# A change to a kernel

A Trainium2 kernel in raw Bass. Each change is traced through the code before it is run; then its result is given, and at the end why.

## The inputs

From the reference program:

~~~python
D_MODEL = 1024
BATCH = 1
SEQ = 256
DEPTH = 1
DEC_BATCH = 8
DEC_SEQ = 4
PAST_LEN = 2048
PAGE_SIZE = 128
D_MIX = D_MODEL
D_RET = D_MIX // 2
D_MOBA = D_MIX - D_RET
RET_HEADS = 4
RET_DK = D_RET // RET_HEADS
RET_DV = D_RET // RET_HEADS
RET_CHUNK = 128
MOBA_HEADS = 8
MOBA_HD = D_MOBA // MOBA_HEADS
MOBA_BLOCK = 256
MOBA_TOPK = 3
MOBA_Q_BLOCK = 64
N_EXPERTS = 32
TOP_K = 4
D_FF = D_MODEL
SWIGLU_LIMIT = 7.0
SWIGLU_ALPHA = 1.702
ROPE_BASE = 10000.0
EPS = 1e-5
D_IN = 4 * D_RET + 3 * D_MOBA
SPLIT_POINTS = (D_RET, 2 * D_RET, 3 * D_RET, 4 * D_RET, 4 * D_RET + D_MOBA, 4 * D_RET + 2 * D_MOBA)
NEG = -1e30
kernel_name = 'hymba_retention_moba_moe_step'
_drawn_inputs = setup_inputs
def setup_inputs(seed: int = 0) -> dict:
    key = jax.random.key(seed)
    ks = jax.random.split(key, 18)
    f32 = jnp.float32
    n_pages = PAST_LEN // PAGE_SIZE
    n_used = DEC_BATCH * n_pages
    n_phys = n_used + n_used // 4
    def nrm(k, shape, s):
        return jax.random.normal(k, shape, f32) * s
    return {
        'x_prompt': nrm(ks[0], (BATCH, SEQ, D_MODEL), 1.0),
        'x_sample': nrm(ks[1], (DEC_BATCH, DEC_SEQ, D_MODEL), 1.0),
        'cache_k': nrm(ks[2], (DEPTH, n_phys, PAGE_SIZE, MOBA_HEADS, MOBA_HD), 1.0),
        'cache_v': nrm(ks[3], (DEPTH, n_phys, PAGE_SIZE, MOBA_HEADS, MOBA_HD), 1.0),
        'state_ret': nrm(ks[4], (DEPTH, DEC_BATCH, RET_HEADS, RET_DK, RET_DV), 0.3),
        'page_table': jax.random.permutation(ks[5], n_phys)[:n_used].reshape(DEC_BATCH, n_pages).astype(jnp.int32),
        'norm1_g': 1.0 + nrm(ks[6], (DEPTH, D_MODEL), 0.02),
        'w_in': nrm(ks[7], (DEPTH, D_MODEL, D_IN), D_MODEL ** -0.5),
        'ret_norm_g': 1.0 + nrm(ks[8], (DEPTH, D_RET), 0.02),
        'w_out': nrm(ks[9], (DEPTH, D_MIX, D_MODEL), D_MIX ** -0.5),
        'norm2_g': 1.0 + nrm(ks[10], (DEPTH, D_MODEL), 0.02),
        'router_w': nrm(ks[11], (DEPTH, D_MODEL, N_EXPERTS), D_MODEL ** -0.5),
        'router_b': nrm(ks[12], (DEPTH, N_EXPERTS), 0.01),
        'w_gate_up': nrm(ks[13], (DEPTH, N_EXPERTS, D_MODEL, 2 * D_FF), D_MODEL ** -0.5),
        'b_gate_up': nrm(ks[14], (DEPTH, N_EXPERTS, 2 * D_FF), 0.01),
        'w_down': nrm(ks[15], (DEPTH, N_EXPERTS, D_FF, D_MODEL), D_FF ** -0.5),
        'b_down': nrm(ks[16], (DEPTH, N_EXPERTS, D_MODEL), 0.01),
        'final_norm_g': 1.0 + nrm(ks[17], (D_MODEL,), 0.02),
    }
def setup_inputs(seed=0):
    import zlib
    import numpy as np
    out = dict(_drawn_inputs(seed))
    spreads = {}
    factors = {'b_gate_up': 8.0, 'b_down': 8.0, 'final_norm_g': 2.853}
    for name, (base, spread) in spreads.items():
        noise = np.random.default_rng([zlib.crc32(name.encode()), seed]).standard_normal(out[name].shape)
        drawn = base * np.exp(spread * noise) if base else spread * noise
        out[name] = __import__('jax').numpy.asarray(drawn.astype(out[name].dtype))
    for name, factor in factors.items():
        out[name] = (out[name] * factor).astype(out[name].dtype)
    return out
~~~

## The kernel

This version passes the check below. Parts that the changes do not touch are left out, as marked.

~~~python
from contextlib import ExitStack
import numpy as np
import concourse.bass as bass
from concourse import mybir
F32 = mybir.dt.float32
I32 = mybir.dt.int32
U32 = mybir.dt.uint32
ALU = mybir.AluOpType
ACT = mybir.ActivationFunctionType
AXX = mybir.AxisListType.X
P = 128
D = 1024
KC = D // P
LP = 256
NS = 32
SEQS = 8
PAGES = 16
TILES = 3
TOK = LP + NS
COLS = (P, P, NS)
E = 32
F2 = 2048
SLOTS = 64
PAIRS = E // 2
ROUNDS = -(-TOK // SLOTS)
# ... lines 26 to 37 left out
RH = 4
# ... lines 39 to 49 left out
def shape_constants():
    parts = []
    def put(name, a):
        full = np.zeros((P, a.shape[1]), np.float32)
        full[: a.shape[0]] = a
        parts.append((name, full))
    put("ident", np.eye(P))
    put("eps", np.full((P, 1), EPS))
    put("lane", np.stack([np.arange(P) % 32, np.arange(P) % 16], 1))
    put("page", 16.0 * (np.arange(P)[:, None] // 16 == np.arange(8)[None]))
    half = 64
    inv = (np.float32(10000.0) ** (-np.arange(half, dtype=np.float32) / half)).astype(np.float32)
    pos = [np.arange(P), P + np.arange(P), PAGES * P + np.arange(NS) % 4]
    ang = [(p.astype(np.float32)[:, None] * inv[None]).astype(np.float32) for p in pos]
    for name, f in (("cos", np.cos), ("sin", np.sin)):
        t = np.zeros((P, TILES * half), np.float32)
        for n, a in enumerate(ang):
            t[: len(a), n * half:(n + 1) * half] = f(a.astype(np.float64))
        put(name, t)
    lg = np.log1p(-np.exp2(-5.0 - np.arange(RH)))
    n = np.arange(P)
    rel = n[None, :] - n[:, None]
    decay = [np.where(rel >= 0, np.exp(np.maximum(rel, 0) * g), 0.0) * KSCALE for g in lg]
    put("decay", np.concatenate(decay, 1))
    seq, step = np.arange(NS) // 4, np.arange(NS) % 4
    same = seq[:, None] == seq[None, :]
    srel = step[None, :] - step[:, None]
    put("decay_s", np.concatenate(
        [np.where(same & (srel >= 0), np.exp(np.maximum(srel, 0) * g), 0.0) * KSCALE for g in lg], 1))
    qd = np.zeros((P, TILES * RH))
    kd = np.zeros((P, TILES * RH))
    for t in range(TILES):
        m, chunk = (n, P) if t < 2 else (step, 4)
        qd[: len(m), t * RH:(t + 1) * RH] = np.exp((m[:, None] + 1.0) * lg)
        kd[: len(m), t * RH:(t + 1) * RH] = np.exp((chunk - 1.0 - m[:, None]) * lg) * KSCALE
    put("q_dec", qd)
    put("k_dec", kd)
    put("causal", np.where(n[None, :] <= n[:, None], 0.0, NEG))
    own = np.full((P, 2, NS), NEG)
    for g in range(2):
        for r in range(P):
# ... lines 91 to 97 stand in the diff
    put("valid", valid)
    put("expert", np.tile(np.eye(E), (P // E, 1)))
    first_late = sum(a.shape[1] for _, a in parts)
    put("iota", np.tile(np.arange(ROUNDS * SLOTS, dtype=np.float32), (P, 1)))
    put("earlier", np.triu(np.ones((P, P)), 1))
    put("ones", np.ones((P, P)))
    table, at = {"late": (first_late, 0)}, 0
# ... lines 105 to 107 left out
    return table, np.ascontiguousarray(np.concatenate([a for _, a in parts], 1))
class Ring:
    def __init__(self, banks, full, empty):
        self.banks, self.full, self.empty, self.n, self.base = banks, full, empty, 0, 0
    def bank(self):
        return self.banks[self.n % 2]
# ... lines 114 to 116 left out
    def filled(self, instruction):
        instruction.then_inc(self.full, 1)
        self.n += 1
        return self.n
    def wait_full(self, eng):
        eng.wait_ge(self.full, self.base + (self.n + 1))
    def emptied(self, instruction):
        instruction.then_inc(self.empty, 1)
        self.n += 1
        return self.n
# ... lines 127 to 131 left out
def build_kernel(nc, t, table, outs):
    with ExitStack() as ctx:
# ... lines 134 to 139 left out
        psum = ctx.enter_context(nc.psum_tensor("psum", [P, 8, 512], F32))
# ... lines 141 to 149 left out
        DN = 16384
# ... lines 151 to 158 left out
        z_rv = at(DN + 5376, TILES, 512)
# ... lines 160 to 163 left out
        def const(name):
            a, n = table[name]
            return consts[:, a:a + n]
        ident = const("ident")
# ... lines 168 to 176 left out
        page_all = at(cur, SEQS * PAGES).bitcast(I32)
        cur += SEQS * PAGES
        v_rows = at(cur, 2 * SEQS).bitcast(U32); cur += 2 * SEQS
# ... lines 180 to 186 left out
        def kt_sb(u):
            return at(KT_AT[u % 4], 4 * 512)
        def qk_heads(c):
            both = at(Q + 2304 + 128 * c, 2, 512)[:, :, 0:160].rearrange("p g (u r) -> p g u r", u=2)
            return both[:, :, :, 0:64].rearrange("p g u (w x) -> p g u w x", w=2)
        HT = cur; cur += 2304
        h_t = at(HT, KC, TOK)
        Z = cur; cur += 4608
        z = at(Z, 3, TILES, 512)
        rot_q = at(Z, TILES, RH, P)
        rot_k = at(Z + TILES * 512, TILES, RH, P)
        ret_o, sig_g = rot_q, rot_k
        k_dec = at(Z + 2 * TILES * 512, TILES, RH, P)
        mv_s = at(cur, 512); cur += 512
        SR = cur; cur += 4096
# ... lines 202 to 211 left out
        v_pages = at(MX + D + 288, 2 * SEQS, 8)
        v_first = at(MX + D + 416, 2 * SEQS)
        turn_1 = at(MX, TILES, RH, 64)
        q_t32 = at(SR, P)
# ... lines 216 to 238 left out
        v_blk = at(DN, SEQS, P)
# ... lines 240 to 284 left out
        before = at(RW + 154, 2, 64)
# ... lines 286 to 294 left out
        iota, earlier = late_const("iota"), late_const("earlier")
# ... lines 296 to 309 left out
        BLOCKS = [4, 5, 6, 0, 1, 2, 3]
        SLOT = [0, 1, 2, 0, 1, 2, 0]
        late_in, st2_stored = sem("late_in"), sem("st2_stored")
        consts_in, tables_in, gains_in, pages_in, router_in, block0_half = map(sem, (
# ... lines 314 to 319 left out
        k_rows_ready, k_trans, k_scored = map(sem, ("k_rows_ready", "k_trans", "k_scored"))
        qt_ready, qk_zero, qk_ready, q_own_ready, o_recip = map(sem, (
            "qt_ready", "qk_zero", "qk_ready", "q_own_ready", "o_recip"))
        state_in, y_in, y_s_in, fg_in, bias_in = map(sem, ("state_in", "y_in", "y_s_in", "fg_in", "bias_in"))
        a_full, a_empty, d_full, d_empty = map(sem, ("a_full", "a_empty", "d_full", "d_empty"))
        act_step, dve_step, pool_step = map(sem, ("act_step", "dve_step", "pool_step"))
        zeroed = sem("zeroed")
        x_rms, x_rstd, x_scaled = map(sem, ("x_rms", "x_rstd", "x_scaled"))
        own_full, own_ready = sem("own_full"), sem("own_ready")
        s_evac = sem("s_evac")
        soft_bias, probs_ready, own_probs = map(sem, ("soft_bias", "probs_ready", "own_probs"))
        v_used = sem("v_used")
# ... lines 332 to 339 stand in the diff
            "wo_full", "y_zero", "y_ready", "y_std", "y_rstd", "hn_ready"))
        lg_full, d4_ready, e4_ready, gates_ready, rank_full = map(sem, (
            "lg_full", "d4_ready", "e4_ready", "gates_ready", "rank_full"))
        gt_full, rank_ready, moe_zero = map(sem, ("gt_full", "rank_ready", "moe_zero"))
        over_ready, work_ready = sem("over_ready"), sem("work_ready")
        wt_in = [sem(f"wt_in{i}") for i in range(RING)]
        w_used, u_read, esel_ready, hn_copied, quarters_ready = map(sem, (
            "w_used", "u_read", "esel_ready", "hn_copied", "quarters_ready"))
        glu_ready, sigm_ready, a_ready, at_full, at_ready, out_ready = map(sem, (
            "glu_ready", "sigm_ready", "a_ready", "at_full", "at_ready", "out_ready"))
        comb_full, comb_added, sgt_full, sgt_ready = map(sem, (
            "comb_full", "comb_added", "sgt_full", "sgt_ready"))
        lin_ready, selg_eq, qdm_zero = sem("lin_ready"), sem("selg_eq"), sem("qdm_zero")
        sel_ready, selg_ready, xt_full, xt_high, xt_ready = map(sem, (
# ... lines 354 to 356 left out
        rw_ready, lg_part, lg_copied, xt_first = map(sem, ("rw_ready", "lg_part", "lg_copied", "xt_first"))
        sq_ready, f_rstd, yo_ready, stored = map(sem, ("sq_ready", "f_rstd", "yo_ready", "stored"))
        y_placed, out_half, final_full, sq_quarters, first_out, last_out, sides_ready = map(sem, (
            "y_placed", "out_half", "final_full", "sq_quarters", "first_out", "last_out", "sides_ready"))
        piece_in = [sem(f"piece_in{i}") for i in range(5)]
        mark = {}
# ... lines 363 to 373 left out
        assert 2 * sum(map(len, K_AT.values())) == K_UNITS
        @block.tensor
        def _(pe):
# ... lines 377 to 391 left out
            def stay_awake(bank, times):
                for _ in range(times):
                    mm(psum[:, bank, :].rearrange("p (a b) -> p a b", a=4), ident,
                       ident.unsqueeze(1).broadcast_to([P, 4, P]), start=True, stop=True)
# ... lines 396 to 426 left out
            def k_unit(u):
                g, n = u // PAGES, u % PAGES
                bank = (4, 6)[u // 4 % 2]
                pe.wait_ge(k_trans, u + 1)
                if u == 0:
                    pe.wait_ge(qk_ready, 1)
                if u % 4 == 0 and u >= 8:
                    pe.wait_ge(s_evac, u // 4 - 1)
                kt = kt_sb(u).rearrange("p (e t) -> p e t", e=16)
                for x in range(4):
                    for c in range(4):
# ... lines 438 to 519 left out
            def value_set(n):
                seq, half = n // 2, n % 2
                g, s = seq // 4, seq % 4
                bank = 6 + seq % 2
                if half == 0:
                    if seq == 0:
                        pe.wait_ge(s_evac, 8)
                    elif seq >= 2:
                        pe.wait_ge(o_evac[seq % 2], seq // 2)
# ... lines 529 to 615 left out
            pe.wait_ge(rot_done, 2)
# ... lines 617 to 625 left out
            pe.wait_ge(qdec_ready, 1)
# ... lines 627 to 641 left out
            pe.wait_ge(kdec_ready, 1)
# ... lines 643 to 666 left out
            def retention_output(tile):
                A.wait_empty(pe)
                for h in range(RH):
                    o = psum[:, A.bank(), h * P:(h + 1) * P]
                    last = mm(o, sc_p[:, tile, h, :], z_rv[:, tile, h * P:(h + 1) * P],
# ... lines 672 to 676 left out
            def sample_retention_output():
                A.wait_empty(pe)
                o = [psum[NS * h:NS * (h + 1), A.bank(), 0:P] for h in range(RH)]
                for h in range(RH):
                    mm(o[h], sc_s[0:NS, h, :], z_rv[0:NS, 2, h * P:(h + 1) * P],
                       start=True, stop=False, skip_group_check=True)
                for s in range(SEQS):
                    for h in range(RH):
                        last = mm(o[h], qdm_flat[:, h, NS * s:NS * (s + 1)], state[:, s, h, :],
                                  start=False, stop=s == SEQS - 1, skip_group_check=True)
                A.filled(last)
            pe.wait_ge(d_empty, sc[2])
            pe.wait_ge(state_in, 16)
            sample_retention_output()
            pe.wait_ge(a_empty, n_st1)
# ... lines 692 to 721 stand in the diff
            for tile, ring in ((0, A), (1, V), (2, A)):
                r = COLS[tile]
                ret_mix.append((ring, transposes(ring, [tmp[0:r, tile, c, :] for c in range(4)], r)))
            mark["ret_mix"] = [(r.full, n) for r, n in ret_mix]
# ... lines 726 to 733 left out
            def logits_sum(tile):
                w = COLS[tile]
                mm(psum[0:w, LOGITS[tile], E * tile:E * (tile + 1)], lg_t[:, H2[tile]:H2[tile] + w], const("expert"),
# ... lines 737 to 739 left out
            def stay_busy(columns):
                mm(psum[:, 1, 0:columns].rearrange("p (a b) -> p a b", b=64), ident,
                   ident[:, 0:64].unsqueeze(1).broadcast_to([P, columns // 64, 64]), start=True, stop=True)
# ... lines 743 to 799 left out
            def gather(n, kk, first=False):
                pe.wait_ge(sel_ready, n + 1)
                home, at_col = (FIRST_XT, 0) if first and kk else ((6, 7), 2 * P * kk)
                for m in range(2):
# ... lines 804 to 809 left out
                    for bank in range(2):
                        cols = slice(512 * bank + 256 * kk + m, 512 * bank + 256 * (kk + 1), 2)
                        o = psum[:, home[bank], at_col + P * m:at_col + P * (m + 1)]
                        rows = slice(NS * bank, NS * (bank + 1))
# ... lines 814 to 850 left out
            def token_sides(e, tile):
                for g in range(2):
                    rows = slice(SLOTS * g, SLOTS * (g + 1))
# ... lines 854 to 856 left out
            def sample_sides(e):
                for j in range(4):
                    rows = slice(SLOTS * (j // 2), SLOTS * (j // 2 + 1))
# ... lines 860 to 1049 left out
        def _(act):
# ... lines 1051 to 1056 left out
            def copy(out, in_, scale=1.0):
                return nc.scalar.activation(out, in_, ACT.Copy, scale=scale)
            def evacuate(out, rows=P, width=512):
                A.wait_full(act)
                A.emptied(copy(out, psum[0:rows, A.bank(), 0:width]))
            def evacuate_sample(out):
                A.wait_full(act)
# ... lines 1064 to 1069 stand in the diff
                    ins = copy(dst[:, k, tile * P:tile * P + w],
                               psum[:, A.bank(), n * w:(n + 1) * w], scale=gains[:, k:k + 1])
                A.emptied(ins)
            def evacuate_t(dst, tile):
                w = COLS[tile]
                A.wait_full(act)
                A.emptied(copy(dst[:, 0:4, tile * P:tile * P + w],
# ... lines 1077 to 1089 left out
            def square_root(tiles):
                nc.scalar.activation(stat[:, 3 + tiles.start:3 + tiles.stop], stat[:, tiles], ACT.Sqrt,
                                     scale=1.0 / D, bias=const("eps")).then_inc(x_rms, 1)
            square(2)
            square_root(slice(2, 3))
            act.wait_ge(x_rstd, 1)
            copy(x_sb[0:NS, 2, :], x_sb[0:NS, 2, :], scale=stat[0:NS, 8:9]).then_inc(x_scaled, 1)
# ... lines 1097 to 1102 left out
            square_root(slice(0, 2))
            act.wait_ge(x_rstd, 2)
            act.wait_ge(zeroed, 2)
            def evacuate_block(dst, tile=0):
                A.wait_full(act)
                A.emptied(copy(dst[:, tile, :], psum[:, A.bank(), :], scale=stat[:, 6 + tile:7 + tile]))
            def evacuate_scores(n):
                act.wait_ge(k_scored, 4 * n + 4)
                copy(s_raw[:, n // 4, 512 * (n % 4):512 * (n % 4 + 1)], psum[:, (4, 6)[n % 2], :])\
# ... lines 1112 to 1122 left out
            def evacuate_pt(g, part):
                half = part // 2
                if g == 1 and part == 0:
                    act.wait_ge(rot_done, 2)
# ... lines 1127 to 1129 left out
            def evacuate_sequence(seq):
                act.wait_ge(v_used, 2 * seq + 2)
                copy(o_raw(seq // 4)[:, seq % 4, :], psum[:, 6 + seq % 2, :]).then_inc(o_evac[seq % 2], 1)
            evacuate_block(z[:, 0])
            act.wait_ge(qt_ready, 1)
            evacuate_sample(z[0:NS, 0, 2, :])
            evacuate_block(z[:, 0], 1)
            evacuate_scores(0)
            evacuate_block(z[:, 1])
            evacuate_scores(1)
            evacuate_block(z[:, 1], 1)
            evacuate_sample(z[0:NS, 1, 2, :])
# ... lines 1142 to 1145 left out
            act.wait_ge(qk_zero, 2)
            for u in range(2):
                for g in range(2):
                    dst = q_own[64 * u:64 * (u + 1), g, :, 16 * u:16 * (u + 1)]
                    src = mq_t[64 * u:64 * (u + 1), :, LP + 16 * g:LP + 16 * (g + 1)]
                    ins = copy(dst.rearrange("p c (i s) -> p c s i", i=4), src.rearrange("p c (s i) -> p c s i", s=4))
# ... lines 1152 to 1159 left out
            evacuate_sample(z[0:NS, 2, 2, :])
            act.wait_ge(a_empty, A.n)
            copy(mv_s[0:NS, :], z[0:NS, 2, 2, :]).then_inc(mvs_ready, 1)
# ... lines 1163 to 1165 left out
            evacuate_sample(z[0:NS, 0, 2, :])
# ... lines 1167 to 1171 left out
            evacuate_sample(z[0:NS, 1, 2, :])
            evacuate_scores(7)
# ... lines 1174 to 1180 stand in the diff
            for b in range(MH):
                ins = nc.scalar.activation(s_prompt[:, b, :], s_prompt[:, b, :], ACT.Exp,
# ... lines 1183 to 1189 left out
            evacuate_sequence(0)
# ... lines 1191 to 1193 left out
            evacuate_sample(z_rg[0:NS, 2, :])
            evacuate_sequence(2)
# ... lines 1196 to 1198 left out
            A.emptied(copy(mix_t[:, 4:6, 0:LP], psum[:, A.bank(), :].rearrange("p (c w) -> p c w", c=2)))
# ... lines 1200 to 1207 left out
            evacuate_sequence(4)
            evacuate(st1.rearrange("p h t -> p (h t)"))
            act.wait_ge(qdec_ready, 1)
            act.wait_ge(kdec_ready, 1)
# ... lines 1212 to 1215 left out
            nc.scalar.activation(stat[:, 63:64], const("eps"), ACT.Sqrt)
# ... lines 1217 to 1238 left out
            nc.scalar.activation(stat[:, 36:48], stat[:, 24:36], ACT.Sqrt, scale=1.0 / P,
                                 bias=const("eps")).then_inc(std_ready, 1)
# ... lines 1241 to 1243 left out
            def root(n, tile):
# ... lines 1245 to 1247 left out
                nc.scalar.activation(stat[:, 12 + tile:13 + tile], stat[:, 9 + tile:10 + tile], ACT.Sqrt,
                                     scale=1.0 / D, bias=const("eps")).then_inc(y_std, 1)
# ... lines 1250 to 1267 left out
            copy(lg_t[:, 0:P + NS], psum[:, 4, P:2 * P + NS]).then_inc(lg_copied, 1)
# ... lines 1269 to 1271 left out
            copy(hn[NS:2 * NS, 2, :], hn[0:NS, 2, :]).then_inc(hn_copied, 1)
# ... lines 1273 to 1289 left out
            def pair(n, ahead):
                for e in range(2):
# ... lines 1292 to 1294 left out
                    copy(at_sb.rearrange("p q t -> p (q t)"), psum[:, 5, :]).then_inc(at_ready, 1)
                    if e == 0:
                        act.wait_ge(sgt_full, n + 2)
                        copy(sgt, psum[:, 7, 0:TILES * P]).then_inc(sgt_ready, 1)
# ... lines 1299 to 1305 left out
            def last_pair(n):
                for e in range(2):
# ... lines 1308 to 1310 left out
                    copy((at_last if e else at_sb).rearrange("p q t -> p (q t)"), psum[:, 5, :]).then_inc(at_ready, 1)
                    if e == 0:
# ... lines 1313 to 1317 left out
                        copy(sgt, psum[:, 5, 0:TILES * P]).then_inc(sgt_ready, 1)
# ... lines 1319 to 1332 left out
            def root_last(tile, total):
                nc.scalar.activation(stat[:, 53 + tile:54 + tile], total, ACT.Sqrt,
                                     scale=1.0 / D, bias=const("eps")).then_inc(sq_ready, 1)
# ... lines 1336 to 1351 left out
            with act.If(more < 1):
                nc.scalar.activation(stat[:, 63:64], stat[:, 9:10], ACT.Sqrt, scale=1.0 / D, bias=const("eps"))
                act.wait_ge(w_used, done + 10)
                copy(out_e[:, 0, :], psum[:, 2, :]).then_inc(first_out, 1)
                act.wait_ge(w_used, done + 12)
                copy(out_e[0:SLOTS, 1, :], psum[0:SLOTS, 1, :]).then_inc(last_out, 1)
                norms()
            chain[0] = linked
            with act.Else():
                act.wait_ge(w_used, done + 10)
                copy(out2[0:64, 0:512], psum[0:64, 2, :])
                copy(out2[0:64, 512:1024], psum[64:128, 2, :]).then_inc(out_ready, 1)
                act.wait_ge(w_used, done + 12)
                copy(out2[64:128, 0:512], psum[0:64, 1, :]).then_inc(out_ready, 1)
# ... lines 1366 to 1370 left out
        def _(dve):
# ... lines 1372 to 1381 left out
            def evacuate_sample(out):
                V.wait_full(dve)
                for j in range(4):
                    ins = v.tensor_copy(out[:, P * j:P * (j + 1)], psum[NS * j:NS * (j + 1), V.bank(), 0:P])
                V.emptied(ins)
# ... lines 1387 to 1393 left out
            def evacuate_t(dst, tile):
                w = COLS[tile]
                V.wait_full(dve)
                V.emptied(v.tensor_copy(dst[:, 0:4, tile * P:tile * P + w],
# ... lines 1398 to 1400 left out
            for s in range(4):
                part = slice(32 * s, 32 * (s + 1))
                ins = v.tensor_scalar(k_rows[part].rearrange("p (g n) -> p g n", g=2),
                                      page_all[part].rearrange("p (g s n) -> p s g n", g=2, s=4)[:, s],
                                      32.0, const("lane")[part, 0:1], ALU.mult, ALU.add)
# ... lines 1406 to 1412 left out
            link(v.tensor_tensor(v_pages, page_all.rearrange("p (n m) -> p n m", m=8),
                                 const("page").unsqueeze(1).broadcast_to([P, 2 * SEQS, 8]), ALU.mult))
            link(v.reduce_sum(v_first, v_pages, axis=AXX))
            v.tensor_scalar(v_rows, v_first, const("lane")[:, 1:2], None, ALU.add).then_inc(v_rows_ready, 1)
# ... lines 1417 to 1427 left out
            dve.wait_ge(zeroed, 2)
            k_transposes(1, 2)
# ... lines 1430 to 1442 stand in the diff
                w = sm[:, g, :]
                gate, peak, bias = w[:, 0:8], w[:, 8:16], w[:, 24:32]
                v.reduce_sum(gate, s, axis=AXX)
                link(v.reduce_max(peak, s, axis=AXX))
                other = gate.unsqueeze(1).broadcast_to([P, 8, 8])
                this = gate.unsqueeze(2).broadcast_to([P, 8, 8])
# ... lines 1449 to 1451 left out
                link(v.tensor_tensor(eq, eq, const("before8").rearrange("p (j i) -> p j i", j=8), ALU.mult))
# ... lines 1453 to 1461 left out
            def evacuate_sequence(seq):
                dve.wait_ge(v_used, 2 * seq + 2)
                v.tensor_copy(o_raw(seq // 4)[:, seq % 4, :], psum[:, 6 + seq % 2, :]).then_inc(o_evac[seq % 2], 1)
            def normalise(g):
                V.wait_full(dve)
                V.emptied(v.tensor_scalar(o_sb[g], psum[:, V.bank(), :], sm[:, g, 51:52], None, ALU.mult))
            def heads_to_mix(g):
# ... lines 1469 to 1475 left out
                V.emptied(ins)
# ... lines 1477 to 1489 left out
            v.tensor_tensor(own_s.rearrange("p g t -> p (g t)"), psum[:, 5, 0:2 * NS],
                            const("own_mask"), ALU.add).then_inc(own_ready, 1)
# ... lines 1492 to 1496 left out
            def rotate(w, waits):
# ... lines 1498 to 1506 left out
                dve.sem_inc(rot_done, 1)
# ... lines 1508 to 1511 left out
            for u in range(6):
# ... lines 1513 to 1517 left out
                else:
                    h = 2 * (u - 2)
                    dst = s_prompt[:, 8 + 2 * h:12 + 2 * h, :].rearrange("p (h b) t -> p h b t", h=2)
                    src = psum[:, V.bank(), :].rearrange("p (h b t) -> p h b t", h=2, b=2)
                    v.tensor_copy(dst[:, :, 0, :], src[:, :, 0, :])
                    ins = v.tensor_tensor(dst[:, :, 1, :], src[:, :, 1, :],
                                          causal.unsqueeze(1).broadcast_to([P, 2, P]), ALU.add)
                n = V.emptied(ins)
# ... lines 1526 to 1532 left out
            v.tensor_tensor(s_prompt[:, 0:8, :], s_prompt[:, 0:8, :],
                            pm[:, 48:56].unsqueeze(2).broadcast_to([P, 8, P]), ALU.mult)
            s1 = s_prompt[:, 8:24, :].rearrange("p (h b) t -> p h (b t)", h=8)
            v.tensor_tensor(s1, s1, pm[:, 56:64].unsqueeze(2).broadcast_to([P, 8, LP]), ALU.mult)\
                .then_inc(p_probs, 1)
            evacuate_sequence(1)
            rotate(rot_k, mark["z4"])
            qd = const("q_dec").rearrange("p (t h) -> p t h", t=TILES)
            kd = const("k_dec").rearrange("p (t h) -> p t h", t=TILES)
            v.tensor_tensor(q_dec, rot_q[:, 1:3], qd[:, 1:3].unsqueeze(3).broadcast_to([P, 2, RH, P]),
                            ALU.mult).then_inc(qdec_ready, 1)
# ... lines 1544 to 1546 left out
            V.emptied(v.tensor_copy(mix_t[:, 6:8, 0:LP],
                                    psum[:, V.bank(), :].rearrange("p (c w) -> p c w", c=2)))
            evacuate_sequence(3)
# ... lines 1550 to 1552 left out
            for semaphore, value in mark["prompt_o"]:
                dve.wait_ge(semaphore, value)
            dve.wait_ge(mv_stored, 32)
# ... lines 1556 to 1561 stand in the diff
            heads_to_mix(0)
            dve.wait_ge(qdm_zero, 1)
            V.wait_full(dve)
            V.emptied(v.tensor_copy(
                qdm[:, :, :, 0:4],
                psum[:, V.bank(), 0:P].rearrange("p (h s i) -> p h s i", h=RH, s=SEQS)))
            for tile in range(2):
                V.wait_full(dve)
                V.emptied(v.tensor_tensor(sc_p[:, tile].rearrange("p h t -> p (h t)"), psum[:, V.bank(), :],
                                          const("decay"), ALU.mult))
            V.wait_full(dve)
            V.emptied(v.tensor_tensor(sc_s[0:NS].rearrange("p h t -> p (h t)"), psum[0:NS, V.bank(), 0:P],
                                      const("decay_s")[0:NS], ALU.mult))
            V.wait_full(dve)
            dve.wait_ge(*mark["st1"])
            for h in range(RH):
                ins = v.scalar_tensor_tensor(st2[:, h, :], st1[:, h, :], GAMMA[h] ** P,
# ... lines 1579 to 1586 stand in the diff
                        s, s, GAMMA[h] ** 4, psum[:, V.bank(), :].rearrange("p (s d) -> p s d", s=4),
                        ALU.mult, ALU.add))
            tm = tmp.rearrange("p t h d -> p (t h) d")
# ... lines 1590 to 1595 left out
            def gated(tiles, wide):
                v.tensor_scalar(means[:, tiles], sums[:, tiles], -1.0 / P, None, ALU.mult).then_inc(mean_ready, 1)
                dve.wait_ge(mean_ready, 1 if wide == 2 else 2)
                link(v.tensor_tensor(tmp[:, tiles], ret_o[:, tiles],
                                     means[:, tiles].unsqueeze(3).broadcast_to([P, wide, RH, P]), ALU.add))
                link(v.tensor_tensor(tmp[:, tiles], tmp[:, tiles], sig_g[:, tiles], ALU.mult))
            dve.wait_ge(*mark["ret_out0"])
            link(v.reduce_sum(pm[0:NS, 8:12], ret_o[0:NS, 2], axis=AXX))
# ... lines 1604 to 1622 stand in the diff
            dve.wait_ge(y_in, 16)
            lo, hi = slice(0, 512), slice(512, D)
            def inverse(n, tile):
                dve.wait_ge(y_std, n + 1)
                v.reciprocal(stat[:, 15 + tile:16 + tile], stat[:, 12 + tile:13 + tile]).then_inc(y_rstd, 1)
            def turned(tile):
                V.wait_full(dve)
                V.emptied(v.tensor_copy(h2_t[:, 4:8, H2[tile]:H2[tile] + P],
# ... lines 1631 to 1646 left out
            def one_hot(n, slots, first, gated):
                dst = selg if gated else sel
                wide = [P, TILES, 2, SLOTS]
                r = rankm[:, :, bass.ds(first, 2)].unsqueeze(3).broadcast_to(wide)
                i = slots.unsqueeze(1).unsqueeze(1).broadcast_to(wide)
# ... lines 1652 to 1656 left out
                w = gates[:, :, bass.ds(first, 2)].unsqueeze(3).broadcast_to(wide)
# ... lines 1658 to 1723 left out
            def pair(n, ahead, gates_of_both_first=False):
                for e in range(2):
# ... lines 1726 to 1729 left out
                    two = lambda w: w.rearrange("p (b f) -> p b f", b=2)
                    v.tensor_scalar(two(g_sb), u[:, :, :, 0], LIMIT, None, ALU.min).then_inc(glu_ready, 1)
# ... lines 1732 to 1790 left out
            def final_norm(n, tile, dst, src, gains):
# ... lines 1792 to 1795 left out
                v.scalar_tensor_tensor(dst, src, r, gains, ALU.mult, ALU.mult).then_inc(yo_ready, 1)
# ... lines 1797 to 1812 left out
            with dve.Else():
# ... lines 1814 to 1829 left out
                for m, what in enumerate((pair_of[0:1, :], r1)):
                    link(v.tensor_tensor(w1, b.unsqueeze(1).broadcast_to([1, EXTRA, 64]),
                                         iota[0:1, 0:EXTRA].unsqueeze(2).broadcast_to([1, EXTRA, 64]),
                                         ALU.is_equal))
                    link(v.tensor_tensor(w1, w1, f1.unsqueeze(1).broadcast_to([1, EXTRA, 64]), ALU.mult))
                    link(v.tensor_tensor(w1, w1, what.unsqueeze(1).broadcast_to([1, EXTRA, 64]), ALU.mult))
# ... lines 1836 to 1852 left out
        def _(pool):
            g_ = nc.gpsimd
# ... lines 1855 to 1859 left out
            link(g_.memset(stat, 0.0))
            pool.sem_inc(zeroed, 1)
            link(g_.memset(z[:, :, 2, :], 0.0))
            pool.sem_inc(zeroed, 1)
            g_.memset(qk.rearrange("p a b c -> p (a b c)"), 0.0).then_inc(qk_zero, 1)
            g_.memset(q_own.rearrange("p a b c -> p (a b c)"), 0.0).then_inc(qk_zero, 1)
            pool.wait_ge(k_rows_ready, 1)
# ... lines 1867 to 1872 stand in the diff
                                        in_offset=bass.IndirectOffsetOnAxis(ap=k_rows[:, u:u + 1], axis=0),
                                        bounds_check=n_phys * 32 - 1).then_inc(k_in[u % 4], 16)
            def v_set(n):
                if n < 2:
                    pool.wait_ge(k_trans, K_UNITS - 2 + 2 * n)
                elif n == 2:
                    pool.wait_ge(k_scored, K_UNITS)
                else:
                    pool.wait_ge(v_used, n - 2)
                if n == 8:
                    pool.wait_ge(*mark["block6"])
# ... lines 1884 to 1895 stand in the diff
                v_set(n)
            link(g_.memset(qdm_flat.rearrange("p a b -> p (a b)"), 0.0))
            pool.sem_inc(qdm_zero, 1)
            for n in range(9, 12):
                v_set(n)
# ... lines 1901 to 1914 stand in the diff
            pool.dma_start(outs[7][0].rearrange("s h k v -> k (s h) v"),
                           state.rearrange("p s h v -> p (s h) v")).then_inc(state_stored, 16)
            pool.wait_ge(*mark["sum1"])
            link(g_.memset(y[:, 2, :], 0.0))
            pool.sem_inc(y_zero, 1)
            pool.wait_ge(router_in, 32)
            g_.tensor_tensor(rw, rw, gain[:, 8:16].unsqueeze(2).broadcast_to([P, KC, E]), ALU.mult)\
                .then_inc(rw_ready, 1)
            wait_all(pool, mark["ret_mix"])
            link(g_.memset(lg.rearrange("p a b -> p (a b)"), 0.0))
            link(g_.memset(out2, 0.0))
            pool.sem_inc(moe_zero, 1)
            pool.wait_ge(*mark["w_out"])
            g_.memset(sgt, 0.0)
            g_.memset(rankm.rearrange("p a b -> p (a b)"), BIG)
            link(g_.memset(gates.rearrange("p a b -> p (a b)"), 0.0))
            pool.sem_inc(moe_zero, 1)
        @block.sync
        def _(sp):
# ... lines 1934 to 1939 left out
            def load_block(b):
                if b >= 3:
                    sp.wait_ge(*mark[f"block{b - 3}"])
                src = w_in[:, :, 512 * BLOCKS[b]:512 * (BLOCKS[b] + 1)] if b < 7 else \
                    w_out[:, :, 512 * (b - 7):512 * (b - 6)]
                sp.dma_start(win[:, b % 3], src).then_inc(win_in[b % 3], 16)
# ... lines 1946 to 1967 left out
            sp.dma_start(state.rearrange("p s h v -> p (s h) v"),
                         t["state_ret"][0].rearrange("s h k v -> k (s h) v")).then_inc(state_in, 16)
            def load_part(e, part, slot):
                if part < 4:
                    src = w_gu[e] if isinstance(e, int) else w_gu[bass.ds(e, 1)].rearrange("a d f -> (a d) f")
                    src, dst = src[256 * part:256 * (part + 1), :], gate_slot[slot]
                else:
                    src = w_dn[e] if isinstance(e, int) else w_dn[bass.ds(e, 1)].rearrange("a d f -> (a d) f")
                    src, dst = src[512 * (part - 4):512 * (part - 3), :], down_slot[slot]
                sp.dma_start(dst, src.rearrange("(p m) n -> p m n", p=P)).then_inc(wt_in[slot], 16)
            def load_turn(t):
                load_part(t // PARTS, t % PARTS, t % RING)
            sp.wait_ge(kdec_ready, 1)
# ... lines 1981 to 1995 left out
            sp.dma_start(ones, t["shape_consts"][:, a:a + n]).then_inc(late_in, 16)
            sp.wait_ge(y_zero, 1)
# ... lines 1998 to 2004 stand in the diff
            for b in range(2):
                sp.dma_start(bgu[E * b:E * (b + 1)],
# ... lines 2007 to 2023 left out
            for part in range(RING + TURNS * TURN, E * PARTS):
# ... lines 2025 to 2028 left out
                elif 2 * PARTS - 4 <= in_pair < 2 * PARTS - 1:
                    piece = in_pair - (2 * PARTS - 4)
                    src = w_dn[E - 2 + piece // 2][512 * (piece % 2):512 * (piece % 2 + 1), :]\
                        .rearrange("(p m) n -> p m n", p=P)
                    sp.dma_start(down_slot[part % RING][:, 0:2], src[:, 0:2]).then_inc(piece_in[piece], 16)
                    sp.dma_start(down_slot[part % RING][:, 2:4], src[:, 2:4]).then_inc(wt_in[part % RING], 16)
                elif in_pair == 2 * PARTS - 1:
                    src = w_dn[E - 1][512:1024, :].rearrange("(p m) n -> p m n", p=P)
                    sp.dma_start(down_slot[part % RING][:, 0:2], src[:, 0:2]).then_inc(piece_in[3], 16)
                    sp.dma_start(down_slot[part % RING][:, 2:3], src[:, 2:3]).then_inc(piece_in[4], 16)
                    sp.dma_start(down_slot[part % RING][:, 3:4], src[:, 3:4]).then_inc(wt_in[part % RING], 16)
# ... lines 2040 to 2083 left out
~~~

## The check

Each version is built for the chip and then run in the instruction-level simulator with its race detector on. The run must end, and the outputs must be finite and agree with the reference within bounds. A version can fail by a data race, a semaphore race, a deadlock, NaN or inf, wrong values, a read of memory that it has not written, or a refusal by the build. The simulator fills memory that was never written with NaN and refuses most reads of bytes that still belong to an earlier tile. The race detector takes semaphore waits and drains, with what follows from them, as order. Queue order serves between TensorE's matmuls and transposes, except in the row-tile case below; on another engine it does not order a compute instruction's write after an earlier compute instruction's read, whatever the distance. It also counts as data races, when nothing orders them, two engines on one PSUM bank and 32-partition quadrant, reads included; two matmuls from different row tiles of one tiling mode into one bank and quadrant; and two Pool instructions in which different Q7 cores both read or both write the same 16 partitions, the cores being counted from each operand's start partition. A wait on an engine's compute instruction covers its earlier compute instructions. Most reads of SBUF or PSUM bytes last written under another tensor's name are refused, padding included.

## Change 1, to the kernel above

~~~diff
--- before.py
+++ after.py
@@ -91,7 +91,7 @@
             s, i = 4 * g + r % 4, r // 4 % 4
             own[r, g, 4 * s:4 * s + i + 1] = 0.0
     put("own_mask", own.reshape(P, -1))
-    put("seq_mask", (seq[:, None] == np.arange(SEQS)[None]) * 1.0)
+    put("seq_mask", np.tile((seq[:, None] == np.arange(SEQS)[None]) * 1.0, (RH, 1)))
     valid = np.ones((P, TILES))
     valid[NS:, 2] = 0.0
     put("before8", np.tile(np.tril(np.ones((8, 8)), -1).reshape(1, 64), (P, 1)))
@@ -332,8 +332,8 @@
         o_evac = [sem(f"o_evac{i}") for i in range(2)]
         p_bias, p_exp, p_probs = map(sem, ("p_bias", "p_exp", "p_probs"))
         mvs_ready, mk_stored, mv_stored = map(sem, ("mvs_ready", "mk_stored", "mv_stored"))
-        rot_done, kdec_ready, qdec_ready, vblk_ready = map(sem, (
-            "rot_done", "kdec_ready", "qdec_ready", "vblk_ready"))
+        rot_done, kdec_ready, qdec_ready, vblk_ready, kgrp_ready = map(sem, (
+            "rot_done", "kdec_ready", "qdec_ready", "vblk_ready", "kgrp_ready"))
         state_new, state_stored, st2_ready = map(sem, ("state_new", "state_stored", "st2_ready"))
         sig_ready, std_ready, ret_ready = map(sem, ("sig_ready", "std_ready", "ret_ready"))
         wo_full, y_zero, y_ready, y_std, y_rstd, hn_ready = map(sem, (
@@ -692,30 +692,32 @@
             retention_output(0)
             retention_output(1)
             value_set(11)
-            def sample_state(h):
-                pe.wait_ge(vblk_ready, h + 1)
-                for half in range(2):
+            def sample_states(two, half):
+                for h in (2 * two, 2 * two + 1):
+                    rows = slice(NS * h, NS * (h + 1))
                     V.wait_empty(pe)
-                    last = mm(psum[:, V.bank(), :], k_dec[0:NS, 2, h, :],
-                              v_blk[0:NS, 4 * half:4 * half + 4, :], start=True, stop=True)
+                    last = mm(psum[:, V.bank(), :], k_dec[rows, 2, 0, :],
+                              v_blk[rows, 4 * half:4 * half + 4, :], start=True, stop=True)
                     V.filled(last)
-                mark[f"vblk{h}"] = (V.full, V.n)
+                mark["states"] = (V.full, V.n)
             attention, retention = range(4, 8), range(4)
             pe.wait_ge(win_in[1], 16 * 3)
-            sample_state(0)
+            pe.wait_ge(vblk_ready, 1)
+            pe.wait_ge(kgrp_ready, 1)
+            sample_states(0, 0)
             output_part(0, 0, 4, attention)
+            sample_states(0, 1)
             value_set(12)
-            sample_state(1)
             pe.wait_ge(own_ready, 1)
             output_part(1, 0, 5, attention)
+            sample_states(1, 0)
             value_set(13)
-            sample_state(2)
+            sample_states(1, 1)
             value_set(14)
             pe.wait_ge(o_evac[0], 4)
             pe.wait_ge(win_in[2], 16 * 3)
             output_part(0, 1, 6, attention)
             value_set(15)
-            sample_state(3)
             sum_groups(1)
             pe.wait_ge(ret_ready, 1)
             ret_mix = []
@@ -1064,6 +1066,12 @@
                 for j in range(4):
                     ins = copy(out[:, P * j:P * (j + 1)], psum[NS * j:NS * (j + 1), A.bank(), 0:P])
                 A.emptied(ins)
+            def evacuate_sample_values():
+                A.wait_full(act)
+                copy(z_rv[:, 2, 0:P], psum[:, A.bank(), 0:P])
+                for j in range(1, 4):
+                    ins = copy(z_rv[0:NS, 2, P * j:P * (j + 1)], psum[NS * j:NS * (j + 1), A.bank(), 0:P])
+                A.emptied(ins)
             def evacuate_scaled(dst, w, tile, chunks, gains):
                 A.wait_full(act)
                 for n, k in enumerate(chunks):
@@ -1174,7 +1182,7 @@
             evacuate_block(z_rv)
             probabilities(0)
             evacuate_block(z_rv, 1)
-            evacuate_sample(z_rv[0:NS, 2, :])
+            evacuate_sample_values()
             for part in range(4):
                 evacuate_pt(0, part)
             act.wait_ge(p_bias, 1)
@@ -1430,13 +1438,6 @@
             q_full, q_n, q_bank = mark["q_sample"]
             dve.wait_ge(q_full, q_n)
             v.transpose(q_t32, psum[:, q_bank, 0:P]).then_inc(qt_ready, 1)
-            dve.wait_ge(qt_ready, 1)
-            dve.wait_ge(qk_zero, 1)
-            for s in range(4):
-                for c in range(4):
-                    src = q_t32[32 * c:32 * (c + 1), :].rearrange("p (u w g s i) -> p s g u w i", u=2, w=2, g=2, s=4)
-                    ins = v.tensor_copy(qk_heads(c)[32 * s:32 * (s + 1), :, :, :, s:16:4], src[:, s])
-            ins.then_inc(qk_ready, 1)
             def choose(g):
                 dve.wait_ge(s_evac, 4 * (g + 1))
                 s = s_raw[:, g, :].rearrange("p (b t) -> p b t", b=8)
@@ -1556,6 +1557,10 @@
             dve.wait_ge(mvs_ready, 1)
             v.tensor_tensor(k_dec, rot_k, kd.unsqueeze(3).broadcast_to([P, TILES, RH, P]),
                             ALU.mult).then_inc(kdec_ready, 1)
+            dve.wait_ge(kdec_ready, 1)
+            for h in range(1, RH):
+                ins = v.tensor_copy(k_dec[NS * h:NS * (h + 1), 2, 0, :], k_dec[0:NS, 2, h, :])
+            ins.then_inc(kgrp_ready, 1)
             evacuate_t(rq_t, 1)
             evacuate_t(rk_t, 1)
             evacuate_t(rk_t, 2)
@@ -1579,8 +1584,8 @@
                                              psum[:, V.bank(), h * P:(h + 1) * P], ALU.mult, ALU.add)
             dve.wait_ge(d_empty, V.emptied(ins))
             dve.sem_inc(st2_ready, 1)
-            def new_states(h):
-                for half in range(2):
+            def new_states(two, half):
+                for h in (2 * two, 2 * two + 1):
                     V.wait_full(dve)
                     s = state[:, 4 * half:4 * half + 4, h, :]
                     V.emptied(v.scalar_tensor_tensor(
@@ -1604,19 +1609,19 @@
             gated(slice(0, TILES, 2), 2)
             dve.wait_ge(*mark["ret_out1"])
             gated(slice(1, 2), 1)
+            dve.wait_ge(state_in, 16)
+            new_states(0, 0)
             dve.wait_ge(std_ready, 1)
             link(v.reciprocal(red, stat[:, 36:48]))
             v.tensor_tensor(tm, tm, red.unsqueeze(2).broadcast_to([P, 12, P]), ALU.mult)\
                 .then_inc(ret_ready, 1)
             evacuate_sequence(5)
-            dve.wait_ge(state_in, 16)
-            new_states(0)
-            new_states(1)
-            new_states(2)
-            evacuate_sequence(7)
-            new_states(3)
+            new_states(0, 1)
+            new_states(1, 0)
+            new_states(1, 1)
             dve.wait_ge(d_empty, V.n)
             dve.sem_inc(state_new, 1)
+            evacuate_sequence(7)
             normalise(1)
             evacuate_scaled(mix_t, P, 1, range(4), gain[:, 16:20])
             heads_to_mix(1)
@@ -1867,6 +1872,15 @@
             for u in range(K_UNITS):
                 if u == 2:
                     pool.wait_ge(win_in[0], 16)
+                if u == 6:
+                    pool.wait_ge(qt_ready, 1)
+                    pool.wait_ge(qk_zero, 1)
+                    for s in range(4):
+                        for c in range(4):
+                            src = q_t32[32 * c:32 * (c + 1), :].rearrange("p (u w g s i) -> p s g u w i",
+                                                                          u=2, w=2, g=2, s=4)
+                            ins = g_.tensor_copy(qk_heads(c)[32 * s:32 * (s + 1), :, :, :, s:16:4], src[:, s])
+                    ins.then_inc(qk_ready, 1)
                 if u >= 4:
                     pool.wait_ge(k_trans, u - 3)
                 pool.indirect_dma_start(out=k_raw[:, u % 4, :], out_offset=None, in_=ck,
@@ -1884,12 +1898,9 @@
                 pool.indirect_dma_start(out=v_flat(n), out_offset=None, in_=cv,
                                         in_offset=bass.IndirectOffsetOnAxis(ap=v_rows[:, n:n + 1], axis=0),
                                         bounds_check=n_phys * 16 - 1).then_inc(v_in[n % 3], 16)
-            def v_block(h):
-                if h:
-                    pool.wait_ge(*mark[f"vblk{h - 1}"])
-                g_.tensor_tensor(v_blk[0:NS],
-                                 z_rv[0:NS, 2, h * P:(h + 1) * P].unsqueeze(1).broadcast_to([NS, SEQS, P]),
-                                 const("seq_mask")[0:NS].unsqueeze(2).broadcast_to([NS, SEQS, P]),
+            def v_blocks():
+                g_.tensor_tensor(v_blk, z_rv[:, 2, 0:P].unsqueeze(1).broadcast_to([P, SEQS, P]),
+                                 const("seq_mask").unsqueeze(2).broadcast_to([P, SEQS, P]),
                                  ALU.mult).then_inc(vblk_ready, 1)
             pool.wait_ge(v_rows_ready, 1)
             for n in range(9):
@@ -1901,14 +1912,9 @@
             pool.wait_ge(tables_in, 16)
             wait_all(pool, mark["z5"])
             pool.wait_ge(*mark["sc"])
-            v_block(0)
-            v_set(12)
-            v_set(13)
-            v_block(1)
-            v_set(14)
-            v_set(15)
-            v_block(2)
-            v_block(3)
+            v_blocks()
+            for n in range(12, 16):
+                v_set(n)
             pool.wait_ge(st2_ready, 1)
             pool.dma_start(outs[4][0, 0].rearrange("h k v -> k h v"), st2).then_inc(st2_stored, 16)
             pool.wait_ge(state_new, 1)
@@ -1998,7 +2004,7 @@
             sp.dma_start(y[0:NS, 2, :], x_s).then_inc(y_s_in, 16)
             sp.wait_ge(st2_ready, 1)
             sp.wait_ge(ret_ready, 1)
-            sp.wait_ge(*mark["vblk3"])
+            sp.wait_ge(*mark["states"])
             load_turn(3)
             load_turn(4)
             sp.wait_ge(state_stored, 16)
~~~

### Trace

1. The hunks, in order.
   - `seq_mask` grows from 32 to 128 rows (tiled RH times).
   - Semaphore `kgrp_ready` is added.
   - PE: `sample_state(h)` becomes `sample_states(two, half)`, with operands at partitions 32h; the calls move among `output_part` and `value_set`; the mark becomes `states`.
   - ACT: `evacuate_sample_values` fills `z_rv[:, 2, 0:P]` on 128 rows.
   - DVE: the qk copies go; three `k_dec` copies come; `new_states(two, half)` is reordered and `evacuate_sequence(7)` moves.
   - Pool: the qk copies arrive at u == 6; one `v_blocks` replaces four; the v_sets run on.
   - SP waits on `states`.

2. Data layout. `np.tile(..., (RH, 1))` of 32x8 gives 128x8, row 32h+t holding the sequence of token t; `put` accepts 128 rows and the width stays 8, so no table offset moves. In `evacuate_sample_values` the old copies took PSUM rows 32j as head j, so the bank's columns 0:P hold head h at rows 32h, all written. `copy(z_rv[:, 2, 0:P], psum[:, A.bank(), 0:P])` keeps that layout, and rows 0-31 get head 0. For j = 1..3 the heads also go to rows 0-31, columns P*j, which `sample_retention_output` reads. One `A.emptied` remains, so the A count is unchanged and mark `z5` still fits.

3. `v_blocks` is `v_blk[32h+t, s, :] = v_h[t] * (seq(t) == s)`. The mask rows are loaded (`tables_in`) and `z_rv` is ordered by `z5`. Do rows 32-127 of `v_blk` at DN, newly written, hit live data? The owners at lines 151-158 are left out; columns 0..1023 from DN were already taken on rows 0-31 under the same `sc` wait, and no printed line puts a partial-height tensor there. The printed lines raise no conflict.

4. `k_dec` copies. `dve.wait_ge(kdec_ready, 1)` stands between the writing `tensor_tensor` and the copies, which the Trainium skill requires for a same-engine read after write. For h = 1, 2, 3 rows 0-31 of head h go to rows 32h of head 0. The sources (heads 1-3, rows 0-31) and destinations (head 0, rows 32+) never overlap. Each copy has one SBUF input, so the two-input quadrant hazard does not arise. Might PE read the destination after its early `kdec_ready` wait? Those state matmuls are left out; sample tokens occupy only rows 0-31 of tile 2. `sample_states` waits `kgrp_ready`, which is on the last copy and covers the earlier ones.

5. Matmul form: lhsT [32, 128] and rhs [32, 4, 128] = 512 columns, one bank; both start at 32h, and the Trainium skill's tensor page allows row positions 0, 32, 64, 96. Row tiles in one bank? The V ring alternates: (0,0) puts h=0 in bank a and h=1 in b. (0,1) puts h=0 in a again and h=1 in b, each after `V.wait_empty`. (1,0) puts h=2 in a, after the DVE evacuated the previous h=0. No two row tiles are in flight in one bank; the wait inside the loop closes it.

6. V order. PE fills (h0,h1) half 0, (h0,h1) half 1, (h2,h3) half 0, (h2,h3) half 1. The DVE's `new_states(0,0)`, `(0,1)`, `(1,0)`, `(1,1)` loop over the same h and use `GAMMA[h] ** 4` on `state[:, 4*half:..., h, :]`. Values match; 8 fills and 8 drains as before, so `V.n` is as before when `sum_groups(1)` and `normalise(1)` follow.

7. `new_states(0, 0)` now writes `state` earlier. PE reads `state` in `sample_retention_output`, which precedes `sample_states` on PE; `V.wait_full` waits on a later PE instruction, covering that read. `state_in` is waited just above.

8. Deadlock through PE and DVE. PE: (0,0); `output_part`; (0,1) needs the drain of (0,0), which on the DVE follows only the `gated` calls, fed by retention outputs issued earlier on PE. `value_set(12)` then needs `v_set(12)`, whose wait is v_used >= 10. (1,0) needs the drain of (0,1), behind `std_ready` and `evacuate_sequence(5)` (v_used 12, from `value_set(11)`, already issued). Does ACT need `value_set(13)` before `std_ready`? Formerly `sample_state(1)` preceded `value_set(13)` and needed `new_states(0)`, itself behind `std_ready`; such a dependence would already have been a cycle. (1,1) needs (1,0) drained; `value_set(14)` needs o_evac[1] >= 3, met by sequence 5. `evacuate_sequence(7)` needs v_used 16, after `value_set(15)`, with nothing on PE before that waiting for sequence 7.

9. Pool's qk copies at u == 6. Units 0-5 are issued first; unit 5 needs k_trans >= 2. `kt_sb(u)` has four slots and PE unit 0 waits `qk_ready`, so DVE can transpose units 0-3 without it. `qt_ready` formerly preceded `qk_ready` on the DVE, so it cannot need unit 6 either: that unit's slot frees only after PE unit 2. Pool reaches u == 6 and posts `qk_ready`. No cycle.

10. Pool core rule. The memset of qk from partition 0 has core 2 on rows 32-47; a copy starting at 32 has core 0 there. `pool.wait_ge(qk_zero, 1)` waits on that memset's increment; the second increment is by Pool's later memset, to other bytes. Among the 16 copies, each operand starts at a multiple of 32 and covers 32 rows, so core 0 or 1 always meets the same 16-row half, for reads of `q_t32` and writes of qk alike. All are SBUF, which Pool may access; free dims are g, u, w, i, four in all.

11. `q_t32` is at SR, where the raw scores may also lie (line left out). `evacuate_scores(0)` waits k_scored 4, which follows PE's `qk_ready` wait, so Pool's reads are done. The DVE's removed waits (qt_ready, qk_zero) guarded only those copies; the DVE's next score work waits on `s_evac`, also behind `qk_ready`.

12. Removed Pool waits on `vblk{h-1}` protected `v_blk` rewriting, now absent. v_sets 12-15 keep their v_used waits 10-13, each freeing slot n % 3. SP's `states` covers the last reads of `v_blk` and `k_dec`. Leftover uses of the old marks in omitted lines cannot be judged.

13. No fault is found. The riskiest new access is Pool's shifted writes into qk after the full-height memset, closed by `pool.wait_ge(qk_zero, 1)`; next is the taller `v_blk` at DN, whose neighbours are not printed. The forecast is a pass.

Verdict before the run: it passes the check (chance of passing: 82 in 100).

### Result

The version failed with a data race.

~~~text
RaceCondition: Serialization hazard (Pool instruction with Q7 core 2 reading SBUF partitions 32-47 then Pool instruction with Q7 core 0 reading SBUF partitions 32-47): the earlier instruction completes at semaphore $117 >= 32 and engine Pool has only waited for $117 >= 16 when the current instruction issues; two Q7 cores both reading, or both writing, the same 16 SBUF partitions at the same time can corrupt data and hang the Pool engine (seen on trn2 hardware). Make the Pool engine wait for the earlier instruction's completion before it issues the current one.
Earlier instruction:
I-4396 :  PL DMACopy out=[dt.float32@arena_set+24576:[[53184, 128], [1, 2048]]] in=[dt.float32@cache_k_set:[[2048, 5120], [1, 2048]], dt.uint32@arena_set+51134:[[53184, 128], [1, 1]], R[Pool_val_5119_4394]] queue=qPoolDynamic mode=Copy oob_is_err=True cce_op=AluOpType.bypass single_packet=False ant_dge_precooked=False  update:S[k_in0]+=16
Current instruction:
I-4404 :  PL TensorCopy out=[dt.float32@arena_set+48954:[[53184, 32], [512, 2], [80, 2], [32, 2], [4, 4]]] in=[dt.float32@arena_set+1744314:[[53184, 32], [16, 2], [32, 4], [1, 4]]] 
~~~

## Trying a fix

The message sets the copy with c = 1, s = 0 (I-4404, input at partition 32, so core 0 reads 32-47) against the gather of unit 4 (I-4396), where core 2 reads that half of its row offsets. That gather completes at `k_in[0]` >= 32, `k_in0` in the message; Pool has waited only for 16. The moved block at `u == 6` set this off: gathers 0-5 precede it, and `k_trans` >= 2 does not cover the last ones. Needed are 32 on slots 0 and 1 and 16 on slots 2 and 3. The same slip stands twice more. Gather 6 reads full height right after the copies, so Pool must wait `qk_ready`. The `q_own` memset writes rows 32-47 by core 2, where copies with s = 1 write by core 0: other bytes, same partitions, so `qk_zero` must reach 2. Waits around the block keep the copies on Pool.

~~~diff
--- before.py
+++ after.py
@@ -1875,5 +1875,7 @@
                 if u == 6:
                     pool.wait_ge(qt_ready, 1)
-                    pool.wait_ge(qk_zero, 1)
+                    pool.wait_ge(qk_zero, 2)
+                    for slot in range(4):
+                        pool.wait_ge(k_in[slot], 32 if slot < 2 else 16)
                     for s in range(4):
                         for c in range(4):
@@ -1882,4 +1884,5 @@
                             ins = g_.tensor_copy(qk_heads(c)[32 * s:32 * (s + 1), :, :, :, s:16:4], src[:, s])
                     ins.then_inc(qk_ready, 1)
+                    pool.wait_ge(qk_ready, 1)
                 if u >= 4:
                     pool.wait_ge(k_trans, u - 3)
~~~

Every gather and both memsets finish before the first copy, and the last copy, which covers the earlier ones, finishes before gather 6. The awaited gathers are already issued and need nothing further, and the next increment of each `k_in` is issued after its wait, so no deadlock or semaphore race is expected. What remains is whatever the first fault hid: the neighbours of the taller `v_blk`, unprinted uses around `q_t32`, and the reordered states, none of which shows a conflict in print. Chance of passing: 77 in 100.

The patched version passed the check.

The run confirms that the waits around the block clear the reported race and that nothing hidden fails; the patched version was not run on a chip. The patch cures the fault. It gives up the overlap of the copies with gathers 2-5 and with gather 6. No run tested alone the waits on slots 2 and 3, `qk_zero` at 2 or `qk_ready`; some may be more than needed. "Every gather" means gathers 0 to 5.

## Why change 1 failed

The deciding rule stands with the check: two Pool instructions clash when different Q7 cores both read, or both write, the same 16 partitions, with cores counted from each operand's start partition. Pool's program order is no substitute for a wait. In the original kernel the copies ran on the DVE, which has no Q7 cores, so the gathers had no such partner.

A run on the chip can go wrong too: the hazard is real on trn2, and the message speaks of corruption and hangs seen there.

The trace in hindsight. Step 10 went wrong. It applied the core rule to the qk memset and among the copies ("core 0 or 1 always meets the same 16-row half"), but not to the Pool neighbours `pool.indirect_dma_start(...)` on either side. Step 9 had even counted units 0-5 as issued, treating them only as a deadlock question.

Step 10 also dismissed the `q_own` memset because it writes "other bytes", while the rule goes by partitions. `pool.wait_ge(qk_zero, 1)` does not ask for that second memset. The `k_trans` waits rest on gathers that Pool issued after it; whether those alone would cover it was not run. The patched version asks for 2, and it also waits for `qk_ready` ahead of unit 6's gather, whose clash with the copies the trace never raised.

To carry over. When a compute instruction whose operands start at partition 32 or above moves onto Pool, compare its core-to-partition map with every unfinished Pool instruction before and after it, including indirect DMAs that read their offsets from SBUF, and require a wait on completion wherever the maps clash, even where the bytes differ.
